# A change to a kernel

A Trainium2 kernel in Tile for eight cores. Each change is traced through the code before it is run; then its result is given, and at the end why.

## The inputs

From the reference program:

~~~python
D_MODEL = 1024
BATCH = 1
SEQ = 256
DEPTH = 1
CONV_WIDTH = 512
CONV_KERNEL = 3
N_HEADS = 8
HEAD_DIM = 64
ATTN_WIDTH = N_HEADS * HEAD_DIM
MOBA_BLOCK = 256
MOBA_TOPK = 3
QUERY_CHUNK = 32
N_GROUPS = 4
EXPERTS_PER_GROUP = 8
N_EXPERTS = N_GROUPS * EXPERTS_PER_GROUP
EXPERT_TOPK = 2
D_EXPERT = 256
LN_EPS = 1e-5
IN_COLS = 3 * CONV_WIDTH + 3 * ATTN_WIDTH + 2 * D_MODEL
SPLITS = [CONV_WIDTH, 2 * CONV_WIDTH, 3 * CONV_WIDTH,
          3 * CONV_WIDTH + ATTN_WIDTH, 3 * CONV_WIDTH + 2 * ATTN_WIDTH,
          3 * CONV_WIDTH + 3 * ATTN_WIDTH, 3 * CONV_WIDTH + 3 * ATTN_WIDTH + D_MODEL]
kernel_name = 'hybrid_conv_moba_hmoe'
_drawn_inputs = setup_float32
def setup_float32(seed: int = 0) -> dict:
    key = jax.random.key(0)
    ks = jax.random.split(key, 16)
    beta = (8.0 * DEPTH) ** -0.25
    nrm = lambda k, shape, sc: jax.random.normal(k, shape, jnp.float32) * sc
    ones = lambda n: jnp.ones((n,), jnp.float32)
    col_scale = jnp.concatenate([
        ones(CONV_WIDTH), ones(CONV_WIDTH), beta * ones(CONV_WIDTH),
        ones(ATTN_WIDTH), ones(ATTN_WIDTH), beta * ones(ATTN_WIDTH), ones(2 * D_MODEL)])
    return {
        'x': nrm(ks[0], (BATCH, SEQ, D_MODEL), 1.0),
        'w_in': nrm(ks[1], (DEPTH, D_MODEL, IN_COLS), D_MODEL ** -0.5) * col_scale,
        'conv_w': nrm(ks[2], (DEPTH, CONV_KERNEL, CONV_WIDTH), CONV_KERNEL ** -0.5),
        'w_out_conv': nrm(ks[3], (DEPTH, CONV_WIDTH, D_MODEL), beta * CONV_WIDTH ** -0.5),
        'w_out_attn': nrm(ks[4], (DEPTH, ATTN_WIDTH, D_MODEL), beta * ATTN_WIDTH ** -0.5),
        'w_o': nrm(ks[5], (DEPTH, D_MODEL, D_MODEL), beta * D_MODEL ** -0.5),
        'ln1_g': 1.0 + nrm(ks[6], (DEPTH, D_MODEL), 0.02),
        'ln1_b': nrm(ks[7], (DEPTH, D_MODEL), 0.02),
        'w_router_group': nrm(ks[8], (DEPTH, D_MODEL, N_GROUPS), D_MODEL ** -0.5),
        'w_router_expert': nrm(ks[9], (DEPTH, D_MODEL, N_EXPERTS), D_MODEL ** -0.5),
        'w_gate': nrm(ks[10], (DEPTH, N_EXPERTS, D_MODEL, D_EXPERT), beta * D_MODEL ** -0.5),
        'w_up': nrm(ks[11], (DEPTH, N_EXPERTS, D_MODEL, D_EXPERT), beta * D_MODEL ** -0.5),
        'w_down': nrm(ks[12], (DEPTH, N_EXPERTS, D_EXPERT, D_MODEL), beta * D_EXPERT ** -0.5),
        'ln2_g': 1.0 + nrm(ks[13], (DEPTH, D_MODEL), 0.02),
        'ln2_b': nrm(ks[14], (DEPTH, D_MODEL), 0.02),
    }
def setup_float32(seed=0):
    import zlib
    import numpy as np
    out = dict(_drawn_inputs(seed))
    spreads = {}
    factors = {'ln1_b': 2.755, 'ln2_g': 7.51, 'ln2_b': 7.873, 'ln1_g': 2.675}
    for name, (base, spread) in spreads.items():
        noise = np.random.default_rng([zlib.crc32(name.encode()), seed]).standard_normal(out[name].shape)
        drawn = base * np.exp(spread * noise) if base else spread * noise
        out[name] = __import__('jax').numpy.asarray(drawn.astype(out[name].dtype))
    for name, factor in factors.items():
        out[name] = (out[name] * factor).astype(out[name].dtype)
    return out
def setup_inputs():
    return {k: jnp.asarray(v).astype(jnp.bfloat16) for k, v in setup_float32(0).items()}
~~~

## The kernel

This version passes the check below.

~~~python
from concourse import mybir
import concourse.bass as bass
from concourse.libnrt import PhysicalAddress
from concourse.kernels.custom_comms.operand import get_peer_info
G8 = [list(range(8))]
BF = mybir.dt.bfloat16
F32 = mybir.dt.float32
I32 = mybir.dt.int32
OP = mybir.AluOpType
AF = mybir.ActivationFunctionType
AX = mybir.AxisListType
ET = mybir.EngineType
ALPHA = 2.0 ** 0.25
ALPHA_HI = 1.1875
BIG = 3.0e38
N1, N2, N3, N4 = 6,5,0,3
W1, W2, W3, W4, W5 = 0,0,8,1,4
MC, MS = ((0, 512), (512, 514)), (1, 12)
FC, FS = ((0, 512), (512, 256), (768, 260)), (5, 11, 13)
SHARD = ("core_a", "core_b", "hbm")
def input_shard_spec():
    return {
        "w_out_conv": (None, None, SHARD),
        "w_out_attn": (None, None, SHARD),
        "w_o": (None, SHARD, None),
        "w_gate": (None, SHARD, None, None),
        "w_up": (None, SHARD, None, None),
        "w_down": (None, SHARD, None, None),
    }
def kernel(tc, ins, outs):
    nc = tc.nc
    with tc.sbuf_pool(name="sb", bufs=1) as sb, tc.psum_pool(name="ps", bufs=5) as pp, tc.psum_pool(name="pw", bufs=1) as pw:
        def T(name, shape, dt=BF):
            return sb.tile(shape, dt, name=name)
        def PS(name, shape, dt=F32):
            return pp.tile(shape, dt, name=name, tag="ps")
        K = Kernel(tc, nc, ins, outs, T, PS)
        K.pwarm = pw.tile([128, 512], F32, name="pwarm")
        K.pz = pw.tile([128, 512], F32, name="pz")
        K.pst = pw.tile([128, 512], F32, name="pst")
        with tc.collective(
            replica_groups=G8,
            shared_outs=[t[:] for t in (K.chsa, K.chsc, K.mrecv, K.lrecv, K.x1t, K.mown, K.cown, K.frecv, K.x2t)],
            sems=14,
        ) as cc:
            K.cc = cc
            with tc.manual_schedule(engines={ET.PE, ET.DVE, ET.Activation, ET.Pool, ET.SP}):
                K.run()
class Kernel:
    def __init__(self, tc, nc, ins, outs, T, PS):
        self.tc, self.nc, self.ins, self.outs, self.T, self.PS = tc, nc, ins, outs, T, PS
        self.chsa = T("chsa", [128, 4, 256])
        self.chsc = T("chsc", [128, 4, 256])
        self.mrecv = T("mrecv", [128, 2, 1026])
        self.lrecv = T("lrecv", [128, 2, 36], F32)
        self.x1t = T("x1t", [128, 2, 1024])
        self.mown = T("mown", [128, 2, 4])
        self.cown = T("cown", [128, 2, 4], F32)
        self.frecv = T("frecv", [128, 2, 1028])
        self.x2t = T("x2t", [128, 2, 1024])
        self.wgu = T("wgu", [128, 4, 8, 512])
        self.wd = T("wd", [128, 4, 2, 1024])
        self.chunks = []
        for i, nm in enumerate(("w_gate", "w_up")):
            for kh in range(2):
                for e in range(4):
                    self.chunks.append((
                        self.wgu[:, e, kh * 4:kh * 4 + 4, i * 256:(i + 1) * 256],
                        ins[nm][0, e].rearrange("(k p) f -> p k f", p=128)[:, kh * 4:kh * 4 + 4, :],
                    ))
        for q in range(4):
            for e2 in range(2):
                self.chunks.append((
                    self.wd[:, 2 * e2:2 * e2 + 2, :, q * 256:(q + 1) * 256],
                    ins["w_down"][0, 2 * e2:2 * e2 + 2].rearrange("e (k p) f -> p e k f", p=128)[:, :, :, q * 256:(q + 1) * 256],
                ))
    def weights(self, n, gate=None):
        for _ in range(min(n, len(self.chunks))):
            dst, src = self.chunks.pop(0)
            self.after(self.nc.sync.dma_start(out=dst, in_=src), gate)
    def after(self, ins, gate):
        if gate is not None:
            self.tc.add_manual_dep(ins.ins, gate.ins.name, mybir.DependencyInfo(mybir.DependencyClass.Sync, mybir.DependencyReason.DATA), reason="exchange first")
    def warm(self, n, cols=512):
        for _ in range(n):
            self.nc.tensor.matmul(self.pwarm[:, 0:cols], lhsT=self.zero[:, 0:128], rhs=self.zero[:, 0:cols], start=True, stop=True)
    def evac(self, i, out, in_):
        if i % 2:
            return self.nc.scalar.copy(out=out, in_=in_)
        return self.nc.vector.tensor_copy(out=out, in_=in_)
    def evac_sum(self, i, out, in_, acc):
        with self.nc.allow_low_precision(reason="summed in float32, rounded once"):
            if i % 2:
                return self.nc.scalar.activation(out=out, in_=in_, func=AF.Copy, accum_out=acc)
            return self.nc.vector.tensor_scalar(out=out, in0=in_, scalar1=1.0, scalar2=None, op0=OP.mult, op1=OP.add, accum_out=acc)
    def run(self):
        tc, nc, ins, outs, T, PS, cc = self.tc, self.nc, self.ins, self.outs, self.T, self.PS, self.cc
        V, S, P, PE, SP = nc.vector, nc.scalar, nc.gpsimd, nc.tensor, nc.sync
        mrecv, lrecv, x1t, mown, cown, frecv, x2t = self.mrecv, self.lrecv, self.x1t, self.mown, self.cown, self.frecv, self.x2t
        wgu, wd = self.wgu, self.wd
        x = ins["x"]
        xt = T("xt", [128, 2, 1024])
        for t in range(2):
            SP.dma_start(out=xt[:, t, :], in_=x[0, t * 128:(t + 1) * 128, :])
        pid_s = nc.scalar.partition_id()
        pid_sp = nc.sync.partition_id()
        pid_g = nc.gpsimd.partition_id()
        pid_v = nc.vector.partition_id()
        wqk = T("wqk", [128, 8, 128])
        wv = T("wv", [128, 8, 64])
        wcx = T("wcx", [128, 8, 128])
        wb = T("wb", [128, 8, 64])
        wg = T("wg", [128, 8, 256])
        win = ins["w_in"][0].rearrange("(k p) c -> p k c", p=128)
        def wslice(eng, pid, dst, sec):
            eng.dma_start(out=dst, in_=win[:, :, bass.ds(pid * 64 + 512 * sec, 64)])
        wslice(S, pid_s, wqk[:, :, 0:64], 3)
        wslice(S, pid_s, wqk[:, :, 64:128], 4)
        wslice(SP, pid_sp, wv[:], 5)
        wslice(SP, pid_sp, wcx[:, :, 0:64], 1)
        wslice(SP, pid_sp, wcx[:, :, 64:128], 2)
        wslice(SP, pid_sp, wb[:], 0)
        for i in (1, 0):
            SP.dma_start(out=wg[:, :, i * 128:(i + 1) * 128], in_=win[:, :, bass.ds(pid_sp * 128 + 3072 + 1024 * i, 128)])
        wouta = T("wouta", [128, 4, 128])
        woutc = T("woutc", [128, 4, 128])
        for dst, nm in ((woutc, "w_out_conv"), (wouta, "w_out_attn")):
            SP.dma_start(out=dst[:], in_=ins[nm][0].rearrange("(q s) c -> q s c", s=4))
        wo = T("wo", [128, 1024])
        SP.dma_start(out=wo[:], in_=ins["w_o"][0])
        zero = self.zero = T("zero", [128, 512])
        V.memset(zero[:], 0.0)
        ident = T("ident", [128, 128])
        P.affine_select(out=ident[:], in_=zero[:, 0:128], pattern=[[-1, 128]], compare_op=OP.not_equal, fill=1.0, base=0, channel_multiplier=1)
        qa = T("qa", [65, 256])
        ka = T("ka", [65, 256])
        P.iota(ka[64:65, :], pattern=[[1, 256]], base=0, channel_multiplier=0, allow_small_or_imprecise_dtypes=True)
        cmask = T("cmask", [128, 256])
        V.memset(cmask[:, 0:128], 0.0)
        P.affine_select(out=cmask[:, 128:256], in_=zero[:, 0:128], pattern=[[-1, 128]], compare_op=OP.is_ge, fill=-1.0e30, base=0, channel_multiplier=1)
        ip = T("ip", [128, 1], I32)
        P.iota(ip[:], pattern=[[0, 1]], base=0, channel_multiplier=1)
        icol = T("icol", [128, 128], I32)
        P.iota(icol[:], pattern=[[1, 128]], base=0, channel_multiplier=0)
        cw = T("cw", [64, 3])
        P.dma_start(out=cw[:], in_=ins["conv_w"][0].rearrange("k c -> c k")[bass.ds(pid_g * 64, 64), :])
        xo = T("xo", [32, 1024])
        P.dma_start(out=xo[:], in_=x[0].rearrange("(t s a) c -> s t a c", t=2, s=8)[bass.ds(pid_g, 1)])
        wrg = T("wrg", [128, 8, 4])
        wre = T("wre", [128, 8, 32])
        P.dma_start(out=wre[:], in_=ins["w_router_expert"][0].rearrange("(p k) c -> p k c", k=8))
        P.dma_start(out=wrg[:], in_=ins["w_router_group"][0].rearrange("(p k) c -> p k c", k=8))
        gb8 = T("gb8", [128, 2, 8])
        for i, nm in enumerate(("ln1_g", "ln1_b")):
            P.dma_start(out=gb8[:, i, :], in_=ins[nm][0].rearrange("(p k) -> p k", k=8))
        incl = T("incl", [128, 128])
        P.affine_select(out=incl[:], in_=zero[:, 0:128], pattern=[[-1, 128]], compare_op=OP.is_gt, fill=1.0, base=0, channel_multiplier=1)
        iot = T("iot", [128, 32])
        P.iota(iot[:], pattern=[[1, 32]], base=1, channel_multiplier=0, allow_small_or_imprecise_dtypes=True)
        ones = T("ones", [128, 128])
        V.memset(ones[:], 1.0)
        bsel = T("bsel", [4, 128])
        bz = T("bz", [4, 128])
        P.affine_select(out=bz[:], in_=ones[0:4, :], pattern=[[1, 128]], compare_op=OP.is_ge, fill=0.0, base=0, channel_multiplier=-32)
        P.affine_select(out=bsel[:], in_=bz[:], pattern=[[-1, 128]], compare_op=OP.is_ge, fill=0.0, base=31, channel_multiplier=32)
        aI = T("aI", [128, 2, 128])
        for i, c in enumerate((ALPHA_HI, ALPHA - ALPHA_HI)):
            P.affine_select(out=aI[:, i, :], in_=zero[:, 0:128], pattern=[[-1, 128]], compare_op=OP.not_equal, fill=c, base=0, channel_multiplier=1)
        lnv = T("lnv", [4, 4, 256])
        for i, nm in enumerate(("ln1_g", "ln1_b", "ln2_g", "ln2_b")):
            P.dma_start(out=lnv[:, i, :], in_=ins[nm][0].rearrange("(j c) -> j c", j=4))
        slp = T("slp", [65, 8], F32)
        for h in range(8):
            V.memset(slp[64:65, h:h + 1], 2.0 ** -(h + 1))
        V.tensor_scalar(out=qa[64:65, :], in0=ones[64:65, 0:1].to_broadcast([1, 256]), scalar1=slp[64:65, bass.ds(pid_v, 1)], scalar2=None, op0=OP.mult)
        u = T("u", [64, 258])
        V.memset(u[:, 0:2], 0.0)
        self.eps = T("eps", [128, 1], F32)
        V.memset(self.eps[:], 1e-5)
        onem = T("onem", [128, 128], F32)
        V.memset(onem[:], 1.0 / 1024)
        lgt = T("lgt", [32, 44], F32)
        V.memset(lgt[:, 0:8], -BIG)
        self.warm(3)
        xT = T("xT", [128, 8, 256])
        for t in range(2):
            for q in range(2):
                pt = PS(f"pt{t}{q}", [128, 4, 128], BF)
                for k in range(4):
                    PE.transpose(pt[:, k, :], xt[:, t, (4 * q + k) * 128:(4 * q + k + 1) * 128], ident[:])
                self.evac(t == 0 and q == 1, xT[:, 4 * q:4 * q + 4, t * 128:(t + 1) * 128], pt[:])
        p32 = T("p32", [128, 1], I32)
        V.tensor_single_scalar(out=p32[:], in_=ip[:], scalar=31, op=OP.bitwise_and)
        p16 = T("p16", [128, 1], I32)
        V.tensor_single_scalar(out=p16[:], in_=ip[:], scalar=15, op=OP.bitwise_and)
        c32 = T("c32", [128, 128], I32)
        V.tensor_single_scalar(out=c32[:], in_=icol[:], scalar=31, op=OP.bitwise_and)
        p32f = T("p32f", [128, 1], F32)
        V.tensor_copy(out=p32f[:], in_=p32[:])
        gmat = T("gmat", [128, 128], F32)
        V.tensor_scalar(out=gmat[:], in0=c32[:], scalar1=p32f[:], scalar2=1.0 / 1024, op0=OP.is_equal, op1=OP.mult)
        gmatA = T("gmatA", [128, 128], F32)
        P.tensor_single_scalar(out=gmatA[:], in_=gmat[:], scalar=ALPHA, op=OP.mult)
        selp = T("selp", [128, 2], F32)
        sel = T("sel", [128, 2, 32])
        selF = T("selF", [128, 2, 32], F32)
        for t in range(2):
            V.tensor_scalar(out=selp[:, t:t + 1], in0=p16[:], scalar1=16.0 * t, scalar2=None, op0=OP.add)
            V.tensor_scalar(out=selF[:, t, :], in0=icol[:, 0:32], scalar1=selp[:, t:t + 1], scalar2=0.5 / ALPHA, op0=OP.is_equal, op1=OP.mult)
        V.tensor_single_scalar(out=sel[:], in_=selF[:], scalar=ALPHA, op=OP.mult)
        selM = T("selM", [128, 2, 128])
        P.tensor_single_scalar(out=selM[:].rearrange("p t (j r) -> p t j r", j=4), in_=sel[:].unsqueeze(2).to_broadcast([128, 2, 4, 32]), scalar=1.0 / 1024, op=OP.mult)
        pq = PS("pq", [64, 256])
        pk = PS("pk", [128, 256])
        for k in range(8):
            PE.matmul(pq[:], lhsT=wqk[:, k, 0:64], rhs=xT[:, k, :], start=k == 0, stop=k == 7, tile_position=(0, 0))
            PE.matmul(pk[64:128, :], lhsT=wqk[:, k, 64:128], rhs=xT[:, k, :], start=k == 0, stop=k == 7, tile_position=(0, 64))
        S.mul(out=qa[0:64, :], in_=pq[:], mul=0.125)
        V.tensor_copy(out=ka[0:64, :], in_=pk[64:128, :])
        pv = PS("pv", [128, 2, 64])
        for t in range(2):
            for k in range(8):
                PE.matmul(pv[:, t, :], lhsT=xT[:, k, t * 128:(t + 1) * 128], rhs=wv[:, k, :], start=k == 0, stop=k == 7)
        dg = T("dg", [64, 3, 64])
        cwf = T("cwf", [64, 3], F32)
        ps0 = PS("ps0", [128, 128])
        PE.matmul(ps0[:], lhsT=qa[:, 0:128], rhs=ka[:, 0:128], start=True, stop=False)
        PE.matmul(ps0[:], lhsT=ident[:], rhs=cmask[:, 128:256], start=False, stop=True)
        ps1 = PS("ps1", [128, 256])
        PE.matmul(ps1[:], lhsT=qa[:, 128:256], rhs=ka[:], start=True, stop=False)
        PE.matmul(ps1[:], lhsT=ident[:], rhs=cmask[:], start=False, stop=True)
        nmx = T("nmx", [128, 2], F32)
        V.tensor_reduce(out=nmx[:, 0:1], in_=ps0[:], axis=AX.X, op=OP.max, negate=True)
        V.tensor_reduce(out=nmx[:, 1:2], in_=ps1[:], axis=AX.X, op=OP.max, negate=True)
        pr = T("pr", [128, 384])
        sm = T("sm", [128, 2], F32)
        vt = T("vt", [128, 2, 64])
        S.copy(out=vt[:], in_=pv[:])
        S.activation(out=pr[:, 0:128], in_=ps0[:], func=AF.Exp, bias=nmx[:, 0:1], scale=1.0, accum_out=sm[:, 0:1])
        S.activation(out=pr[:, 128:384], in_=ps1[:], func=AF.Exp, bias=nmx[:, 1:2], scale=1.0, accum_out=sm[:, 1:2])
        rs = T("rs", [128, 2], F32)
        pn = T("pn", [128, 384])
        V.reciprocal(out=rs[:, 0:1], in_=sm[:, 0:1])
        V.tensor_scalar(out=pn[:, 0:128], in0=pr[:, 0:128], scalar1=rs[:, 0:1], scalar2=None, op0=OP.mult)
        V.reciprocal(out=rs[:, 1:2], in_=sm[:, 1:2])
        V.tensor_scalar(out=pn[:, 128:384], in0=pr[:, 128:384], scalar1=rs[:, 1:2], scalar2=None, op0=OP.mult)
        V.tensor_copy(out=cwf[:], in_=cw[:])
        for k in range(3):
            V.tensor_scalar(out=dg[:, k, :], in0=ident[0:64, 0:64], scalar1=cwf[:, k:k + 1], scalar2=None, op0=OP.mult)
        pcx = PS("pcx", [128, 256])
        for k in range(8):
            PE.matmul(pcx[:], lhsT=wcx[:, k, :], rhs=xT[:, k, :], start=k == 0, stop=k == 7)
        cxs = T("cxs", [64, 256], F32)
        S.copy(out=cxs[:], in_=pcx[64:128, :])
        ppt = PS("ppt", [128, 3, 128], BF)
        pb = PS("pb", [64, 256])
        pT = T("pT", [128, 3, 128])
        cha = T("cha", [128, 256])
        chc = T("chc", [64, 256])
        def proj_b(k0):
            for k in range(k0, k0 + 4):
                PE.matmul(pb[:], lhsT=wb[:, k, :], rhs=xT[:, k, :], start=k == 0, stop=k == 7)
        proj_b(0)
        for i in range(3):
            PE.transpose(ppt[:, i, :], pn[:, i * 128:(i + 1) * 128], ident[:])
        V.tensor_copy(out=pT[:], in_=ppt[:])
        V.tensor_tensor(out=u[:, 2:258], in0=pcx[0:64, :], in1=cxs[:], op=OP.mult)
        proj_b(4)
        bs = T("bs", [64, 256], F32)
        S.copy(out=bs[:], in_=pb[:])
        po = PS("po", [64, 256])
        PE.matmul(po[:, 0:128], lhsT=vt[:, 0, :], rhs=pT[:, 0, :], start=True, stop=True)
        PE.matmul(po[:, 128:256], lhsT=vt[:, 0, :], rhs=pT[:, 1, :], start=True, stop=False)
        PE.matmul(po[:, 128:256], lhsT=vt[:, 1, :], rhs=pT[:, 2, :], start=False, stop=True)
        pcv = PS("pcv", [64, 256])
        for k in range(3):
            PE.matmul(pcv[:], lhsT=dg[:, k, :], rhs=u[:, k:k + 256], start=k == 0, stop=k == 2)
        S.copy(out=cha[0:64, :], in_=po[:])
        gate = V.tensor_tensor(out=chc[:], in0=bs[:], in1=pcv[:], op=OP.mult)
        kw = dict(repeat="R (p s) f -> S (R p) s f", sizes={"R": 8, "p": 16, "s": 4})
        nA = cc.remote_dma_broadcast_einops(self.chsa[:], cha[0:64, :], remote_sem=cc.sems[7], **kw)
        nC = cc.remote_dma_broadcast_einops(self.chsc[:], chc[:], remote_sem=cc.sems[0], **kw)
        cc.wait_inc(cc.sems[7], nA, acquire=[self.chsa[:]])
        cc.wait_inc(cc.sems[0], nC, acquire=[self.chsc[:]])
        self.weights(N1, gate)
        P.memset(x2t[:, :, 0:512], 0.0)
        th = T("th", [128, 2, 256], F32)
        for i in (1, 0):
            pg = PS(f"pg{i}", [128, 256])
            for k in range(8):
                PE.matmul(pg[:], lhsT=wg[:, k, i * 128:(i + 1) * 128], rhs=xT[:, k, :], start=k == 0, stop=k == 7)
            S.activation(out=th[:, i, :], in_=pg[:], func=AF.Tanh, scale=0.5)
        wc = T("wc", [128, 8, 36], F32)
        for c0, c1, w in ((0, 4, wrg), (4, 36, wre)):
            V.scalar_tensor_tensor(out=wc[:, :, c0:c1], in0=w[:], scalar=ALPHA, in1=gb8[:, 0, :].unsqueeze(2).to_broadcast([128, 8, c1 - c0]), op0=OP.mult, op1=OP.mult)
        xs = T("xs", [32, 2], F32)
        P.memset(xs[:], 0.0)
        bT = T("bT", [128, 8, 32])
        P.tensor_copy(out=bT[:], in_=gb8[:, 1, :].unsqueeze(2).to_broadcast([128, 8, 32]))
        pxt = PS("pxt", [128, 8, 32], BF)
        for k in range(8):
            PE.transpose(pxt[:, k, :], xo[:, k::8], ident[0:32, 0:32])
        xoT = T("xoT", [128, 8, 32])
        S.copy(out=xoT[:], in_=pxt[:])
        pwt = PS("pwt", [128, 8, 128], BF)
        for k in range(8):
            PE.transpose(pwt[:, k, :], wo[:, k::8], ident[:])
        woT = T("woT", [128, 8, 128])
        for i in range(2):
            S.copy(out=woT[:, 4 * i:4 * i + 4, :], in_=pwt[:, 4 * i:4 * i + 4, :])
        wcs = T("wcs", [128, 36], F32)
        V.tensor_reduce(out=wcs[:], in_=wc[:].rearrange("p k c -> p c k"), axis=AX.X, op=OP.add)
        y0 = T("y0", [128, 2, 256], F32)
        yT = T("yT", [128, 256])
        py = [PS(f"py{i}", [128, 256]) for i in range(2)]
        for i, w, c in ((1, wouta, self.chsa), (0, woutc, self.chsc)):
            for r in range(4):
                PE.matmul(py[i][:], lhsT=w[:, r, :], rhs=c[:, r, :], start=r == 0, stop=r == 3)
        V.scalar_tensor_tensor(out=y0[:, 1, :], in0=th[:, 1, :], scalar=1.0, in1=py[1][:], op0=OP.add, op1=OP.mult)
        for t in range(2):
            c = slice(t * 128, (t + 1) * 128)
            V.scalar_tensor_tensor(out=y0[:, 0, c], in0=th[:, 0, c], scalar=1.0, in1=py[0][:, c], op0=OP.add, op1=OP.mult)
            V.tensor_tensor(out=yT[:, c], in0=y0[:, 0, c], in1=y0[:, 1, c], op=OP.add)
        lnb = T("lnb", [128, 4, 256])
        for i in range(2):
            pl = PS(f"pl{i}", [128, 512])
            PE.matmul(pl[:], lhsT=bsel[:], rhs=lnv[:, 2 * i:2 * i + 2, :].rearrange("p a b -> p (a b)"), start=True, stop=True)
            S.copy(out=lnb[:, 2 * i:2 * i + 2, :].rearrange("p a b -> p (a b)"), in_=pl[:])
        pcm = PS("pcm", [128, 36])
        PE.matmul(pcm[:], lhsT=onem[:], rhs=wcs[:], start=True, stop=True)
        V.tensor_tensor(out=wc[:], in0=wc[:], in1=pcm[:].unsqueeze(1).to_broadcast([128, 8, 36]), op=OP.subtract)
        wc2 = T("wc2", [128, 2, 8, 36])
        S.copy(out=wc2[:, 0], in_=wc[:])
        P.tensor_tensor(out=wc2[:, 1], in0=wc[:], in1=wc2[:, 0], op=OP.subtract)
        z, pmn = self.pz[:, 0:256], self.pst[:, 8:10]
        for i in range(2):
            for j in range(4):
                PE.matmul(z[32 * j:32 * j + 32, :], lhsT=aI[0:32, i, 0:32], rhs=xo[:, j * 256:(j + 1) * 256], start=i == 0, stop=False, tile_position=(0, 32 * j))
        for k in range(8):
            PE.matmul(self.pst[0:32, 24:25], lhsT=xoT[:, k, :], rhs=ones[:, 0:1], start=k == 0, stop=k == 7)
        mixs = T("mixs", [128, 2, 1026])
        lps = T("lps", [128, 2, 36], F32)
        nM = [0, 0]
        for h in range(2):
            for t in range(2):
                pm = PS(f"pm{t}{h}", [128, 512])
                PE.matmul(pm[:], lhsT=yT[:, t * 128:(t + 1) * 128], rhs=wo[:, h * 512:(h + 1) * 512], start=True, stop=True)
                gate = self.evac_sum(t, mixs[:, t, h * 512:(h + 1) * 512], pm[:], mixs[:, t, 1024 + h:1025 + h])
            nM[h] = self.scatter(cc.sems[MS[h]], mrecv, mixs, *MC[h])
        pww = PS("pww", [128, 36])
        for k in range(8):
            for i in range(2):
                PE.matmul(pww[:], lhsT=woT[:, k, :], rhs=wc2[:, i, k, :], start=k + i == 0, stop=k + i == 8)
        wow = T("wow", [128, 2, 36])
        S.copy(out=wow[:, 0, :], in_=pww[:])
        V.tensor_tensor(out=wow[:, 1, :], in0=pww[:], in1=wow[:, 0, :], op=OP.subtract)
        pcb = PS("pcb", [32, 36])
        for c0, c1, w in ((0, 4, wrg), (4, 36, wre)):
            for k in range(8):
                PE.matmul(pcb[:, c0:c1], lhsT=bT[:, k, :], rhs=w[:, k, :], start=k == 0, stop=k == 7)
        cst = T("cst", [32, 36], F32)
        S.copy(out=cst[:], in_=pcb[:])
        plp = PS("plp", [128, 2, 36])
        for t in range(2):
            for i in range(2):
                PE.matmul(plp[:, t, :], lhsT=yT[:, t * 128:(t + 1) * 128], rhs=wow[:, i, :], start=i == 0, stop=i == 1)
        S.copy(out=lps[:], in_=plp[:])
        S.preload_act_table_set("natural_log_exp_and_others")
        nL = cc.remote_dma_broadcast_einops(lrecv[:], lps[:], remote_sem=cc.sems[8], rearrange="R (S a) t c -> S (R a) t c", sizes={"S": 8, "a": 16})
        self.weights(N2, gate)
        x1 = T("x1", [128, 256])
        V.tensor_copy(out=xs[:, 0:1], in_=self.pst[0:32, 24:25])
        PE.matmul(pmn, lhsT=gmatA[0:32, :], rhs=xs[:], start=True, stop=False)
        self.warm(W2)
        for h in range(2):
            c0, w = MC[h]
            cc.wait_inc(cc.sems[MS[h]], nM[h], acquire=[mrecv[:, :, c0:c0 + w]])
            self.ln_add(z, mrecv, sel, (2 * h, 2 * h + 1))
        for t in range(2):
            PE.matmul(pmn, lhsT=selM[:, t, :], rhs=mrecv[:, t, 1024:1026], start=False, stop=t == 1)
        plg = PS("plg", [32, 36])
        for k in range(8):
            for i in range(2):
                PE.matmul(plg[:], lhsT=xoT[:, k, :], rhs=wc2[:, i, k, :], start=k + i == 0, stop=False)
        rstd, gate = self.ln("1", z, pmn, gmat, lnb[:, 0, :], lnb[:, 1, :], x1)
        cc.wait_inc(cc.sems[8], nL, acquire=[lrecv[:]])
        for t in range(2):
            PE.matmul(plg[:], lhsT=selF[:, t, :], rhs=lrecv[:, t, :], start=False, stop=t == 1)
        self.weights(N3, gate)
        n1 = [0, 0]
        for j in range(4):
            n1[j // 2] += cc.remote_dma_broadcast_einops(
                x1t[:, :, j * 256:(j + 1) * 256], x1[32 * j:32 * j + 32, :], remote_sem=cc.sems[2 + 7 * (j // 2)],
                repeat="R (t a) c -> S (R a) t c", sizes={"R": 8, "a": 16})
        gtop = T("gtop", [32, 8], F32)
        etop = T("etop", [32, 8], F32)
        gpen = T("gpen", [32, 4], F32)
        el = T("el", [32, 32], F32)
        msk = T("msk", [32, 32])
        V.scalar_tensor_tensor(out=lgt[:, 8:44], in0=plg[:], scalar=rstd[0:32, :], in1=cst[:], op0=OP.mult, op1=OP.add)
        V.max(out=gtop[:], in_=lgt[:, 0:12])
        V.tensor_scalar(out=gpen[:], in0=lgt[:, 8:12], scalar1=gtop[:, 0:1], scalar2=-1.0e30, op0=OP.is_lt, op1=OP.mult)
        V.tensor_tensor(
            out=el[:].rearrange("p (g e) -> p g e", g=4),
            in0=lgt[:, 12:44].rearrange("p (g e) -> p g e", g=4),
            in1=gpen[:].unsqueeze(2).to_broadcast([32, 4, 8]),
            op=OP.add,
        )
        gate = V.max(out=etop[:], in_=el[:])
        V.tensor_scalar(out=msk[:], in0=el[:], scalar1=etop[:, 1:2], scalar2=None, op0=OP.is_ge)
        n = cc.remote_dma_broadcast_einops(mown[:], msk[:], remote_sem=cc.sems[3], rearrange="R (t a) (S e) -> S (R a) t e", sizes={"R": 8, "S": 8, "a": 16})
        cc.wait_inc(cc.sems[3], n, acquire=[mown[:]])
        self.weights(N4, gate)
        gsh = T("gsh", [32, 4], F32)
        gex = T("gex", [32, 4], F32)
        gsum = T("gsum", [32, 1], F32)
        esh = T("esh", [32, 32], F32)
        eex = T("eex", [32, 32], F32)
        eem = T("eem", [32, 32], F32)
        esum = T("esum", [32, 1], F32)
        comb = T("comb", [32, 32], F32)
        V.tensor_scalar(out=gsh[:], in0=lgt[:, 8:12], scalar1=gtop[:, 0:1], scalar2=None, op0=OP.subtract)
        S.activation(out=gex[:], in_=gsh[:], func=AF.Exp, accum_out=gsum[:])
        V.tensor_scalar(out=esh[:], in0=el[:], scalar1=etop[:, 0:1], scalar2=None, op0=OP.subtract)
        S.activation(out=eex[:], in_=esh[:], func=AF.Exp)
        S.preload_act_table(AF.Tanh)
        V.scalar_tensor_tensor(out=eem[:], in0=msk[:], scalar=1.0, in1=eex[:], op0=OP.mult, op1=OP.mult, accum_out=esum[:])
        V.tensor_tensor(out=esum[:], in0=esum[:], in1=gsum[:], op=OP.mult)
        V.reciprocal(out=esum[:], in_=esum[:])
        gate = V.tensor_scalar(out=comb[:], in0=eem[:], scalar1=esum[:], scalar2=None, op0=OP.mult)
        self.warm(W3)
        ppos = PS("ppos", [128, 2, 4])
        PE.matmul(ppos[:, 0, :], lhsT=incl[:], rhs=mown[:, 0, :], start=True, stop=True)
        PE.matmul(ppos[:, 1, :], lhsT=ones[:], rhs=mown[:, 0, :], start=True, stop=False)
        PE.matmul(ppos[:, 1, :], lhsT=incl[:], rhs=mown[:, 1, :], start=False, stop=True)
        for i in range(2):
            for j in range(4):
                PE.matmul(z[32 * j:32 * j + 32, :], lhsT=aI[:, i, 32 * j:32 * j + 32], rhs=x1[:], start=i == 0, stop=False, tile_position=(0, 32 * j))
        pmk = T("pmk", [128, 2, 4])
        V.tensor_tensor(out=pmk[:], in0=ppos[:], in1=mown[:], op=OP.mult)
        n = cc.remote_dma_broadcast_einops(cown[:], comb[:], remote_sem=cc.sems[4], rearrange="R (t a) (S e) -> S (R a) t e", sizes={"R": 8, "S": 8, "a": 16})
        cc.wait_inc(cc.sems[4], n, acquire=[cown[:]])
        self.weights(99, gate)
        s = T("s", [128, 8, 32])
        V.tensor_tensor(
            out=s[:],
            in0=iot[:].unsqueeze(1).to_broadcast([128, 8, 32]),
            in1=pmk[:].rearrange("p t e -> p (t e)").unsqueeze(2).to_broadcast([128, 8, 32]),
            op=OP.is_equal,
        )
        self.warm(W4)
        sf = s[:].rearrange("p (t e) s -> p t (e s)", t=2)
        xg = T("xg", [128, 8, 128])
        for q in range(2):
            cc.wait_inc(cc.sems[2 + 7 * q], n1[q], acquire=[x1t[:, :, q * 512:(q + 1) * 512]])
            for i in range(2):
                pgx = PS(f"pgx{q}{i}", [128, 2, 128])
                for k in range(2):
                    kk = q * 4 + 2 * i + k
                    for t in range(2):
                        PE.matmul(pgx[:, k, :], lhsT=x1t[:, t, kk * 128:(kk + 1) * 128], rhs=sf[:, t, :], start=t == 0, stop=t == 1)
                self.evac(i, xg[:, kk - 1:kk + 1, :], pgx[:])
        sw = T("sw", [128, 8, 32])
        V.tensor_tensor(
            out=sw[:], in0=s[:],
            in1=cown[:].rearrange("p t e -> p (t e)").unsqueeze(2).to_broadcast([128, 8, 32]),
            op=OP.mult,
        )
        swf = sw[:].rearrange("p (t e) s -> p t (e s)", t=2)
        pga = PS("pga", [128, 256])
        pup = PS("pup", [128, 256])
        def gate_up(i, p_):
            for k in range(8):
                for e in range(4):
                    PE.matmul(p_[32 * e:32 * e + 32, :], lhsT=xg[:, k, 32 * e:32 * e + 32], rhs=wgu[:, e, k, i * 256:(i + 1) * 256], start=k == 0, stop=k == 7, tile_position=(0, 32 * e))
        gate_up(0, pga)
        self.warm(1)
        gate_up(1, pup)
        pmn = self.pst[:, 16:20]
        xs1 = T("xs1", [128, 4], F32)
        P.memset(xs1[:], 0.0)
        V.tensor_reduce(out=xs1[:, 0:1], in_=x1[:], axis=AX.X, op=OP.add)
        tg = T("tg", [128, 256], F32)
        S.activation(out=tg[:], in_=pga[:], func=AF.Tanh, scale=0.5)
        gg = T("gg", [128, 256], F32)
        V.scalar_tensor_tensor(out=gg[:], in0=tg[:], scalar=1.0, in1=pga[:], op0=OP.add, op1=OP.mult)
        psw = PS("psw", [128, 2, 128], BF)
        for t in range(2):
            PE.transpose(psw[:, t, :], swf[:, t, :], ident[:])
        swT = T("swT", [128, 2, 128])
        S.copy(out=swT[:], in_=psw[:])
        self.warm(1)
        PE.matmul(pmn, lhsT=gmatA[:], rhs=xs1[:], start=True, stop=False)
        hh = T("hh", [128, 256])
        hT = T("hT", [128, 2, 128])
        for f in range(2):
            V.tensor_tensor(out=hh[:, f * 128:(f + 1) * 128], in0=gg[:, f * 128:(f + 1) * 128], in1=pup[:, f * 128:(f + 1) * 128], op=OP.mult)
            ph = PS(f"ph{f}", [128, 128], BF)
            PE.transpose(ph[:], hh[:, f * 128:(f + 1) * 128], ident[:])
            self.evac(1 - f, hT[:, f, :], ph[:])
        self.warm(1)
        yd = T("yd", [128, 1024])
        fsum = T("fsum", [128, 2, 1028])
        nF = []
        def down(q):
            pyd = PS(f"pyd{q}", [128, 256])
            for f in range(2):
                for e in range(4):
                    PE.matmul(pyd[32 * e:32 * e + 32, :], lhsT=hT[:, f, 32 * e:32 * e + 32], rhs=wd[:, e, f, q * 256:(q + 1) * 256], start=f == 0, stop=f == 1, tile_position=(0, 32 * e))
            self.evac(q + 1, yd[:, q * 256:q * 256 + 256], pyd[:])
        def scat(q):
            c = slice(q * 256, (q + 1) * 256)
            for t in range(2):
                pf = PS(f"pf{q}{t}", [128, 256])
                PE.matmul(pf[:], lhsT=swT[:, t, :], rhs=yd[:, c], start=True, stop=True)
                self.evac_sum(t, fsum[:, t, c], pf[:], fsum[:, t, 1024 + q:1025 + q])
        for q, ahead in enumerate(((0, 1), (), (2,), (3,))):
            for d in ahead:
                down(d)
            scat(q)
            if q in (1, 2):
                self.warm(1)
            if q:
                nF.append(self.scatter(cc.sems[FS[q - 1]], frecv, fsum, *FC[q - 1]))
        S.preload_act_table_set("natural_log_exp_and_others")
        self.warm(W5)
        x2 = T("x2", [128, 256])
        for q, js in enumerate(((0, 1), (2,), (3,))):
            c0, w = FC[q]
            cc.wait_inc(cc.sems[FS[q]], nF[q], acquire=[frecv[:, :, c0:c0 + w]])
            self.ln_add(z, frecv, sel, js)
        for t in range(2):
            PE.matmul(pmn, lhsT=selM[:, t, :], rhs=frecv[:, t, 1024:1028], start=False, stop=t == 1)
        self.ln("2", z, pmn, gmat, lnb[:, 2, :], lnb[:, 3, :], x2)
        for arm in tc.SwitchCoreId([ET.Pool], n=256):
            r = arm.logical % 8
            chip = [PhysicalAddress(arm.pa.node_id, arm.pa.rid, i) for i in range(8)]
            to = get_peer_info(arm.pa, next(p for p in chip if p.to_logical() % 8 == 0))
            pieces = [
                ([bass.Src(x2[32 * j + 16 * t:32 * j + 16 * t + 16, :])],
                 [bass.Dst(x2t[16 * r:16 * r + 16, t, j * 256:(j + 1) * 256], rid=to.peer_routing_id, pnc=to.peer_pid, write_sem=cc.sems[6].sem)])
                for t in range(2) for j in range(2)
            ]
            cc.remote_dma_fused([bass.RemoteDMATransfer(dma_engine_mask=to.peer_dma_mask, pieces=pieces)])
            n = 0
            for j in (2, 3):
                n += cc.remote_dma_broadcast_einops(
                    x2t[:, :, j * 256:(j + 1) * 256], x2[32 * j:32 * j + 32, :], remote_sem=cc.sems[10],
                    repeat="R (t a) c -> S (R a) t c", sizes={"R": 8, "a": 16})
            if r == 0:
                cc.wait_inc(cc.sems[6], sum(bin(get_peer_info(p, arm.pa).peer_dma_mask).count("1") for p in chip), acquire=[x2t[:, :, 0:512]])
        cc.wait_inc(cc.sems[10], n, acquire=[x2t[:, :, 512:1024]])
        out = outs[0][0].rearrange("(t p) c -> p t c", t=2)
        for h in range(2):
            c = slice(h * 512, (h + 1) * 512)
            (SP, S)[h].dma_start(out=out[:, :, c], in_=x2t[:, :, c])
    def scatter(self, sem, dst, src, c0, w):
        c = slice(c0, c0 + w)
        return self.cc.remote_dma_broadcast_einops(dst[:, :, c], src[:, :, c], remote_sem=sem, rearrange="R (S a) t c -> S (R a) t c", sizes={"S": 8, "a": 16})
    def ln_add(self, z, recv, sel, js):
        for t in range(2):
            for j in js:
                self.nc.tensor.matmul(z[32 * j:32 * j + 32, :], lhsT=sel[:, t, :], rhs=recv[:, t, j * 256:(j + 1) * 256], start=False, stop=t == 1, tile_position=(0, 32 * j))
    def ln(self, tag, z, pmn, gmat, g, b, out):
        nc, T = self.nc, self.T
        V, S, P, PE = nc.vector, nc.scalar, nc.gpsimd, nc.tensor
        nmean = T("nmean" + tag, [128, 1], F32)
        V.tensor_reduce(out=nmean[:], in_=pmn, axis=AX.X, op=OP.add, negate=True)
        m2 = T("m2" + tag, [128, 1], F32)
        V.scalar_tensor_tensor(out=m2[:], in0=nmean[:], scalar=nmean[:], in1=self.eps[:], op0=OP.mult, op1=OP.subtract, reverse1=True)
        sq = T("sq" + tag, [128, 256])
        sqs = T("sqs" + tag, [128, 1], F32)
        S.activation(out=sq[:], in_=z, func=AF.Square, accum_out=sqs[:])
        zc = T("zc" + tag, [128, 256], F32)
        V.scalar_tensor_tensor(out=zc[:], in0=z, scalar=nmean[:], in1=g, op0=OP.add, op1=OP.mult)
        PE.matmul(self.pst[:, 0:1], lhsT=gmat[:], rhs=sqs[:], start=True, stop=True)
        lnv = T("logv" + tag, [128, 1], F32)
        S.activation(out=lnv[:], in_=self.pst[:, 0:1], func=AF.Ln, bias=m2[:], scale=1.0)
        rstd = T("rstd" + tag, [128, 1], F32)
        S.activation(out=rstd[:], in_=lnv[:], func=AF.Exp, scale=-0.5)
        return rstd, V.scalar_tensor_tensor(out=out[:], in0=zc[:], scalar=rstd[:], in1=b, op0=OP.mult, op1=OP.add)
~~~

## The check

Each version is built for the chip and then run in the instruction-level simulator with its race detector on. The run must end, and the outputs must be finite and agree with the reference within bounds. A version can fail by a data race, a semaphore race, a deadlock, NaN or inf, wrong values, a read of memory that it has not written, or a refusal by the build. The simulator fills memory that was never written with NaN and refuses most reads of bytes that still belong to an earlier tile. Tile gives a tile its slot at its first write; tiles of one tag take their slots in the order in which the code first writes them, while other ready work may be reordered; a deadlock over slots is found when the kernel is built.

## Change 1, to the kernel above

~~~diff
--- before.py
+++ after.py
@@ -69,10 +69,10 @@
                         ins[nm][0, e].rearrange("(k p) f -> p k f", p=128)[:, kh * 4:kh * 4 + 4, :],
                     ))
         for q in range(4):
-            for e2 in range(2):
+            for e, n in ((0, 2), (2, 2)) if q < 3 else ((0, 2), (2, 1), (3, 1)):
                 self.chunks.append((
-                    self.wd[:, 2 * e2:2 * e2 + 2, :, q * 256:(q + 1) * 256],
-                    ins["w_down"][0, 2 * e2:2 * e2 + 2].rearrange("e (k p) f -> p e k f", p=128)[:, :, :, q * 256:(q + 1) * 256],
+                    self.wd[:, e:e + n, :, q * 256:(q + 1) * 256],
+                    ins["w_down"][0, e:e + n].rearrange("e (k p) f -> p e k f", p=128)[:, :, :, q * 256:(q + 1) * 256],
                 ))
     def weights(self, n, gate=None):
         for _ in range(min(n, len(self.chunks))):
@@ -508,16 +508,34 @@
                 for e in range(4):
                     PE.matmul(pyd[32 * e:32 * e + 32, :], lhsT=hT[:, f, 32 * e:32 * e + 32], rhs=wd[:, e, f, q * 256:(q + 1) * 256], start=f == 0, stop=f == 1, tile_position=(0, 32 * e))
             self.evac(q + 1, yd[:, q * 256:q * 256 + 256], pyd[:])
+        hs = T("hs", [128, 2, 4, 256])
+        def spread():
+            for f in range(2):
+                for e2 in range(2):
+                    phs = PS(f"phs{f}{e2}", [128, 2, 256])
+                    for e in range(2):
+                        r = slice(64 * e2 + 32 * e, 64 * e2 + 32 * e + 32)
+                        PE.matmul(phs[:, e, :], lhsT=hh[r, f * 128:(f + 1) * 128], rhs=swT[r, :, :].rearrange("p t c -> p (t c)"), start=True, stop=True, tile_position=(64 * e2 + 32 * e, 0))
+                    self.evac(e2, hs[:, f, 2 * e2:2 * e2 + 2, :], phs[:])
+        def last():
+            pf = [PS(f"pf3{t}", [128, 256]) for t in range(2)]
+            for e in range(4):
+                for t in range(2):
+                    for f in range(2):
+                        PE.matmul(pf[t][:], lhsT=hs[:, f, e, t * 128:(t + 1) * 128], rhs=wd[:, e, f, 768:1024], start=e + f == 0, stop=e + f == 4)
+            for t in range(2):
+                self.evac_sum(t, fsum[:, t, 768:1024], pf[t][:], fsum[:, t, 1027:1028])
         def scat(q):
             c = slice(q * 256, (q + 1) * 256)
             for t in range(2):
                 pf = PS(f"pf{q}{t}", [128, 256])
                 PE.matmul(pf[:], lhsT=swT[:, t, :], rhs=yd[:, c], start=True, stop=True)
                 self.evac_sum(t, fsum[:, t, c], pf[:], fsum[:, t, 1024 + q:1025 + q])
-        for q, ahead in enumerate(((0, 1), (), (2,), (3,))):
+        spread()
+        for q, ahead in enumerate(((0, 1), (), (2,), ())):
             for d in ahead:
                 down(d)
-            scat(q)
+            (last if q == 3 else lambda: scat(q))()
             if q in (1, 2):
                 self.warm(1)
             if q:
~~~

### Trace

1. The diff, in order.
 - `__init__`, chunk list: for `q < 3` the pairs `(0, 2), (2, 2)` remain; for `q == 3` they become `(0, 2), (2, 1), (3, 1)`. It touches `self.wd` slices, `ins["w_down"]` and the chunk count.
 - `hs`: a new SBUF tile [128, 2, 4, 256] in bf16.
 - `spread()`: four PSUM tiles `phs{f}{e2}` [128, 2, 256] F32 in tag `ps`, eight matmuls with row `tile_position`, and four copies into `hs`.
 - `last()`: two PSUM tiles `pf30`, `pf31`, sixteen matmuls from `hs` and `wd`, and two `evac_sum` calls into `fsum`.
 - The loop: `spread()` runs first, `down(3)` goes, and `last()` replaces `scat(3)`.

2. Chunks. Gate and up give 2 × 2 × 4 = 16; down gives 2 + 2 + 2 + 3 = 9, so 25 where there were 24. `weights(N1)` takes 6, `weights(N2)` 5, N3 is 0, N4 is 3, which makes 14, and `weights(99, gate)` takes the other 11. For q = 3 the slices are experts 0:2, 2:3 and 3:4, columns 768:1024. The source `e (k p) f -> p e k f` gives [128, 1, 2, 256] for n = 1, the same shape as `wd[:, 2:3, :, 768:1024]`. Every byte of the block is loaded once. The names `e` and `n` are local to `__init__` and nothing later there reads them. Closed.

3. Space. `hs` takes 2 × 4 × 256 × 2 = 4096 bytes per partition. The largest tiles are `wgu` at 4 × 8 × 512 × 2 = 32768 bytes and `wd` at 16384; most others are 4 KiB or less. The growth is small. Each `phs` tile takes 2 × 256 × 4 = 2048 bytes, exactly one bank. `ps` has 5 slots and `pw` three banks, so all 8 banks are in use, as before.

4. Operands of `spread`. For e2 = 0, e = 0: `r` = 0:32, `lhsT = hh[0:32, f*128:...]` is [32, 128], `rhs = swT[0:32]` flattens to [32, 256], and the output `phs[:, 0, :]` is [128, 256]. The tile position is (0, 0). For e = 1: `r` = 32:64, position (32, 0), output `phs[:, 1, :]`. For e2 = 1 the rows are 64:96 and 96:128, positions (64, 0) and (96, 0). Row starts match the operands' partitions and the output starts at partition 0, so the positions agree with what the Trainium skill's TensorE page asks. `hh` has both halves written by the `for f` loop before, and `swT` by `S.copy(out=swT[:], in_=psw[:])`. Legal and initialised.

5. Arithmetic of `spread` and `last`. Row 32e + s of `hh` is slot s of expert e. Row 32e + s of `swT[:, t, :]` holds that slot's weight for the 128 tokens of half t. So `hs[:, f, e, :]` is the weighted activation by feature and token, columns t*128 onward being half t. `last` sums `hs[:, f, e, t*128:(t+1)*128]` transposed times `wd[:, e, f, 768:1024]` over e and f, which equals `swT` applied to the down product. `start=e + f == 0` holds only at e = 0, f = 0; `stop=e + f == 4` only at e = 3, f = 1. `pf30` and `pf31` are separate banks, so the interleaved groups do not clear each other's bits. The values agree apart from where bf16 rounding falls.

6. Does the second `start=True` in a `phs` bank ruin the first half? It clears written bits over the bank but not data, and the first group is a single finished matmul. Nothing later accumulates there. Closed for accumulation.

7. Do the two matmuls of one `phs` tile collide? They are neighbours on TensorE:
 `PE.matmul(phs[:, e, :], lhsT=hh[r, ...], rhs=swT[r, :, :]..., start=True, stop=True, tile_position=(64 * e2 + 32 * e, 0))`.
 For `phs00`, e = 0 uses row tile 0 and columns 0:256; e = 1 uses row tile 32 and columns 256:512. One `phs` is one 2 KiB bank, and each output spans partitions 0:128, hence all four quadrants. Both have K = 32 and M = 128, so they use one tiling mode with different row groups.
 The Trainium skill's TensorE page says that LDWEIGHTS for a non-conflicting row group is pulled ahead and that matmuls on different row groups run together, starting about 4 ns apart. FIFO start and end does not keep them apart in time: a 256-column stream lasts far longer than that gap. The skill's PSUM page says that different row tiles may not access one PSUM bank at the same time, that software must synchronise them, and that such writes raise the collision error, or give silently wrong sums at 1-2 columns.
 Disjoint columns do not help, because the conflict is by bank and quadrant.

8. Does anything put a wait between them? The code adds no dependency there, no instruction of another engine lies between e = 0 and e = 1, and `evac` comes only after both. Tile gives two TensorE instructions queue order only, which does not cover different row tiles. So the pair is unordered in the sense that matters, in `phs00`, `phs01`, `phs10` and `phs11` alike. In `phs01` the rows are 64 and 96, with the same result.

9. Is the passing code's own row use of this kind? `aI[0:32, i, 0:32]` with position (0, 32j) stays in row tile 0 and differs in column tile, on disjoint partitions of `z`. `down` uses `tile_position=(0, 32 * e)` with full K = 128, again column tiles on disjoint partitions. Different column tiles may share a bank on disjoint partitions by the skill's rule. The new pairs differ in row tile over the same partitions, so that case does not cover them.

10. Slots in `ps`. The order of first writes is `ph0`, `ph1`, the four `phs`, `pyd0`, `pyd1`, `pf00`, `pf01`, and onward to `pf30`, `pf31`. Each `phs` is released by one copy that needs only its own matmuls; `last` holds two slots at once, out of five. No reader waits on a later tile, so no cycle appears.

11. The tail. `fsum[:, t, 768:1024]` and column 1027 are written by `last` for both t. The scatter for q = 3 sends columns 768 to 1028 with sums 1024 to 1026 written by `scat(0..2)`. `yd[:, 768:1024]` is no longer written, and only `scat(3)` read it. The waits on `cc.sems[FS[q]]` keep three entries in `nF`. No semaphore changed.

12. Weighing. Shapes, sums, initialisation, slots and semaphores close. The fault that remains is in `spread`: two row tiles write one PSUM bank, on the same quadrants, back to back with only queue order, on every core and in each of four tiles. It is met before any later output exists, and counts as a PSUM bank conflict. The forecast is a failure by data race at the `phs` matmuls; the residual doubt is whether the simulator models the overlap of row tiles.

Verdict before the run: it fails with a data race (chance of passing: 14 in 100).

### Result

The version failed with a data race.

~~~text
concourse.bass_interp.WorkerRaceCondition: Worker process crashed during simulation: 1 (exit code 1), 2 (exit code 1), 3 (exit code 1), 4 (exit code 1), 5 (exit code 1), 6 (exit code 1), 7 (exit code 1), 8 (exit code 1)
Worker 1 raised bass_rust.PsumBankConflict: PSUM bank conflict (core 0): PE WRITE(phs00_805) and the earlier PE WRITE(phs00_805) both use PSUM bank 1, partitions 0-31, and nothing orders them: the earlier instruction is PE instruction #630 and engine PE is only synchronized with PE instructions through #619. PSUM collision: two Tensor Engine matmuls from different row tiles (stationary operands at SBUF partitions 0 and 32, tiling mode 32x128) write the same PSUM bank quadrant (partitions 0-127 and 0-127) without ordering. The PE array runs different row tiles of one tiling mode concurrently; o [cut]
Prior Instruction I-806 :  PE Matmult wait:S[Activation_88]>=30 out=[dt.float32@phs00_805_set:[[512, 128], [1, 256]]] in=[dt.bfloat16@swT_787_set:[[256, 32], [1, 256]], dt.bfloat16@hh_791_set:[[256, 32], [1, 128]]] start_tensor_calc=True stop_tensor_calc=True tile_size=(32, 128) tile_position=(0, 0) ldweights=False  layer=timed_kernel
Current Instruction I-807 :  PE Matmult out=[dt.float32@phs00_805_set+256:[[512, 128], [1, 256]]] in=[dt.bfloat16@swT_787_set+8192:[[256, 32], [1, 256]], dt.bfloat16@hh_791_set+8192:[[256, 32], [1, 128]]] start_tensor_calc=True stop_tensor_calc=True tile_size=(32, 128) tile_position=(32, 0) ldweights=False  update:S[PE_88]+=3 layer=timed_kernel
Prior Instruction Traceback:
File "kernel.py", line 48, in kernel
K.run()
File "kernel.py", line 534, in run
spread()
File "kernel.py", line 518, in spread
PE.matmul(phs[:, e, :], lhsT=hh[r, f * 128:(f + 1) * 128], rhs=swT[r, :, :].rearrange("p t c -> p (t c)"), start=True
~~~

## Trying a fix

Steps 7 and 8 found this: the message names `phs00`, PSUM bank 1, stationary operands at partitions 0 and 32, and PE synchronised only through #619 against #630. A repair must give each row tile its own bank; grouping the two `f` halves by expert does so with four tiles.

~~~diff
--- before.py
+++ after.py
@@ -511,11 +511,10 @@
         hs = T("hs", [128, 2, 4, 256])
         def spread():
-            for f in range(2):
-                for e2 in range(2):
-                    phs = PS(f"phs{f}{e2}", [128, 2, 256])
-                    for e in range(2):
-                        r = slice(64 * e2 + 32 * e, 64 * e2 + 32 * e + 32)
-                        PE.matmul(phs[:, e, :], lhsT=hh[r, f * 128:(f + 1) * 128], rhs=swT[r, :, :].rearrange("p t c -> p (t c)"), start=True, stop=True, tile_position=(64 * e2 + 32 * e, 0))
-                    self.evac(e2, hs[:, f, 2 * e2:2 * e2 + 2, :], phs[:])
+            for e in range(4):
+                phs = PS(f"phs{e}", [128, 2, 256])
+                r = slice(32 * e, 32 * e + 32)
+                for f in range(2):
+                    PE.matmul(phs[:, f, :], lhsT=hh[r, f * 128:(f + 1) * 128], rhs=swT[r, :, :].rearrange("p t c -> p (t c)"), start=True, stop=True, tile_position=(32 * e, 0))
+                self.evac(e, hs[:, :, e, :], phs[:])
         def last():
             pf = [PS(f"pf3{t}", [128, 256]) for t in range(2)]
~~~

Both matmuls of a `phs` tile now use row tile 32e, where queue order suffices, and neighbouring row tiles write different banks. Reuse of a slot waits for the copy that follows its matmuls. Four tiles of 2048 bytes remain in five slots. The copy into `hs[:, :, e, :]` is strided but covers the same elements. The remaining risk is a second fault in `last` or the split loads that the first one hid; the trace closes both, so a pass is likely. Chance of passing: 88 in 100.

The patched version passed the check.

The passing run shows the fault gone and shows none behind it in `last` or the split loads; no chip ran it. The patch cures it, keeping `last()`, four `phs` tiles and four copies. "A repair must give each row tile its own bank" is too strong: a wait between the two writes would also do. The two writes of a tile now share a row tile. No printed line needs the same mend.

## Why change 1 failed

The PSUM page of the Trainium skill gives the deciding rule: row tiles of one tiling mode run concurrently and may not write the same bank quadrant unless software orders them. Before the change every `tile_position` had row 0, and `scat(3)` contracted over all 128 rows of `swT`, so no two row tiles met in a bank.

A chip would meet the fault too: the skill reports error 1004 for such writes at four or more fp32 columns, and these are far wider.

The trace in hindsight. Steps 7 and 8 decided it and hold: the first named the pair and the shared bank, the second found no wait between the two writes.

Recounts hold: 25 chunks against 24, with 6 + 5 + 0 + 3 = 14 taken before the last 11; 4096 bytes for `hs`.

Step 10 leaves out how many `phs` tiles `spread` can hold at once, but its conclusion of no cycle stands, as each is freed by its own copy; the patched version keeps four such tiles, and its build found no deadlock.

The failing run settles step 12's doubt whether the simulator models row-tile overlap. The passing run bears out the sums, chunks and slots that the trace closed.

To carry over. When matmuls of one tiling mode with different row `tile_position` values write one PSUM bank, check whether their outputs share a quadrant and whether a wait or an explicit drain lies between them; disjoint columns and queue order do not separate them.
